# A change to a kernel

A Trainium2 kernel in raw Bass. Each change is traced through the code before it is run; then its result is given, and at the end why.

## The inputs

From the reference program:

~~~python
D_MODEL = 1024
BATCH = 1
SEQ = 128
DEPTH = 2
DEC_BATCH = 1
DEC_SEQ = 512
PAST_LEN = 128
GRID_W = 64
D_SSM = 1024
HEAD_DIM_SSM = 64
N_HEADS_SSM = D_SSM // HEAD_DIM_SSM
N_GROUPS_SSM = 4
D_STATE = 128
D_CONV = 5
SSD_CHUNK = 128
CONV_DIM = D_SSM + 2 * N_GROUPS_SSM * D_STATE
D_GMLP = 1024
N_GROUPS_GMLP = 8
GMLP_GROUP_DIM = D_GMLP // N_GROUPS_GMLP
GMLP_CHUNK = 128
IN_SIZES = (CONV_DIM, D_SSM, 2 * N_HEADS_SSM, D_GMLP, D_GMLP, D_GMLP, D_MODEL, D_MODEL)
D_IN = CONV_DIM + D_SSM + 2 * N_HEADS_SSM + 3 * D_GMLP + 2 * D_MODEL
EPS = 1e-6
kernel_name = 'hybrid_ssd_gmlp_diffusion_step'
_drawn_inputs = setup_inputs
def setup_inputs(seed: int = 0) -> dict:
    key = jax.random.key(seed)
    ks = jax.random.split(key, 24)
    nrm = jax.random.normal
    f32 = jnp.float32
    dt_lo = CONV_DIM + D_SSM
    dt_hi = dt_lo + 2 * N_HEADS_SSM
    w_in = nrm(ks[5], (DEPTH, D_MODEL, D_IN), f32) * D_MODEL ** -0.5
    w_in = w_in.at[:, :, dt_lo:dt_hi].multiply(0.1)
    dt_init = jnp.exp(jax.random.uniform(ks[8], (DEPTH, 2, N_HEADS_SSM), f32,
                                         np.log(1e-3), np.log(1e-1)))
    dt_bias = dt_init + jnp.log(-jnp.expm1(-dt_init))
    return {
        'x_prompt': nrm(ks[0], (BATCH, SEQ, D_MODEL), f32),
        'x_sample': nrm(ks[1], (DEC_BATCH, DEC_SEQ, D_MODEL), f32),
        'state_ssm': 0.5 * nrm(ks[2], (DEC_BATCH, DEPTH, 2, N_HEADS_SSM, HEAD_DIM_SSM, D_STATE), f32),
        'c': nrm(ks[3], (DEC_BATCH, D_MODEL), f32),
        'c_ctx': nrm(ks[4], (D_MODEL,), f32),
        'w_ada': nrm(ks[6], (DEPTH, D_MODEL, 3 * D_MODEL), f32) * 0.5 * D_MODEL ** -0.5,
        'b_ada': 0.01 * nrm(ks[7], (DEPTH, 3 * D_MODEL), f32),
        'norm_w': 1.0 + 0.1 * nrm(ks[9], (DEPTH, D_MODEL), f32),
        'w_in': w_in,
        'conv_w': nrm(ks[10], (DEPTH, D_CONV, CONV_DIM), f32) * D_CONV ** -0.5,
        'conv_b': 0.01 * nrm(ks[11], (DEPTH, CONV_DIM), f32),
        'dt_bias': dt_bias,
        'a_log': jnp.log(jax.random.uniform(ks[12], (DEPTH, 2, N_HEADS_SSM), f32, 1.0, 16.0)),
        'd_skip': 1.0 + 0.1 * nrm(ks[13], (DEPTH, N_HEADS_SSM), f32),
        'ssm_norm_w': 1.0 + 0.1 * nrm(ks[14], (DEPTH, D_SSM), f32),
        'w_out_m': nrm(ks[15], (DEPTH, D_SSM, D_MODEL), f32) * D_SSM ** -0.5,
        'sgu_ln_w': 1.0 + 0.1 * nrm(ks[16], (DEPTH, D_GMLP), f32),
        'sgu_ln_b': 0.1 * nrm(ks[17], (DEPTH, D_GMLP), f32),
        'w_sp': nrm(ks[18], (DEPTH, N_GROUPS_GMLP, GMLP_CHUNK, GMLP_CHUNK), f32) * GMLP_CHUNK ** -0.5,
        'b_sp': 1.0 + 0.1 * nrm(ks[19], (DEPTH, N_GROUPS_GMLP, GMLP_CHUNK), f32),
        'w_out_g': nrm(ks[20], (DEPTH, D_GMLP, D_MODEL), f32) * D_GMLP ** -0.5,
        'w_out': nrm(ks[21], (DEPTH, D_MODEL, D_MODEL), f32) * D_MODEL ** -0.5,
        'final_norm_w': 1.0 + 0.1 * nrm(ks[22], (D_MODEL,), f32),
    }
def setup_inputs(seed=0):
    import zlib
    import numpy as np
    out = dict(_drawn_inputs(seed))
    spreads = {}
    factors = {'conv_b': 2.886,
     'd_skip': 12.576,
     'sgu_ln_w': 5.518,
     'sgu_ln_b': 4.897,
     'b_sp': 5.325,
     'ssm_norm_w': 2.768}
    for name, (base, spread) in spreads.items():
        noise = np.random.default_rng([zlib.crc32(name.encode()), seed]).standard_normal(out[name].shape)
        drawn = base * np.exp(spread * noise) if base else spread * noise
        out[name] = __import__('jax').numpy.asarray(drawn.astype(out[name].dtype))
    for name, factor in factors.items():
        out[name] = (out[name] * factor).astype(out[name].dtype)
    return out
~~~

## The kernel

This version passes the check below. Parts that the changes do not touch are left out, as marked.

~~~python
from contextlib import ExitStack
import concourse.bass as bass
from concourse import mybir
P = 128
DEPTH, DM = 2, 1024
KC = DM // P
CTX, LAT = 128, 512
TOK = CTX + LAT
HALF = TOK // 2
GW, GH = 64, LAT // 64
NCH = TOK // P
NH, HD, NG = 16, 64, 4
# ... lines 13 to 16 left out
CW = CTX + PAD + LAT
LAT0 = CTX + PAD
RAW = CW + 2 * PAD
PITCH = (RAW + 7) // 8 * 8
# ... lines 21 to 34 left out
DTG = 4
WQ = 4
KS = [k + KC // 2 * half for k in range(KC // 2) for half in (0, 1)]
# ... lines 38 to 42 left out
    for L in range(DEPTH):
# ... lines 44 to 103 left out
JOBS_FIRST = [(0, q, h) for q in (1, 0) for h in (0, 1)]
NF = len(JOBS_FIRST)
JOBS_LATER = [(0, 2, 0), (0, 2, 1)] + [(1, q, h) for q in (1, 0, 2) for h in (0, 1)]
# ... lines 107 to 132 left out
        self.eng, self.sem, self.n = eng, sem, 0
# ... lines 134 to 137 left out
    def wait(self, n=None):
# ... lines 139 to 142 left out
def build(nc, xT, wts, wada, cT, bada, normw, finalw, ssmw, convw, dtb, alog, dskip, lnw, lnb,
# ... lines 144 to 187 left out
    xr = place("xr", [P, KC, TOK], r_x)
# ... lines 189 to 191 left out
    p_hi = place("p_hi", [P, KC, TOK + 2], r_bc, F32R)
# ... lines 193 to 198 left out
    scp = place("scp", [P, KC, 32], r_t + 20 * PITCH)
# ... lines 200 to 227 left out
    ada_row = place("ada_row", [P, 2, 512], r_a1)
# ... lines 229 to 249 left out
    amul = new("amul", [P, DEPTH, 2, KC])
# ... lines 251 to 254 left out
    convw_sb = new("convw_sb", [P, DEPTH, NCONV, TAPS + 1])
    dtb_sb = new("dtb_sb", [P, DEPTH])
    ea = new("ea", [32, DEPTH])
    ea_bc = new("ea_bc", [P, DEPTH, 32])
    dskip_sb = new("dskip_sb", [P, DEPTH, NH])
    lnw_sb = new("lnw_sb", [P, DEPTH, KC])
    bst = new("bst", [P, NCH, 12])
    mv = new("mv", [P, NCH, 2])
    rv = new("rv", [P, NCH, 1])
    rst = new("rst", [P, 2, NCH])
    eps_sb = new("eps_sb", [P, 1])
    warm = new("warm", [P, 1])
    lnb_sb = new("lnb_sb", [P, KC])
    bsh = new("bsh", [P, RAWT + 1, 2])
    sel = new("sel", [P, 32])
    acc = [ctx.enter_context(nc.psum_tensor(f"acc{i}", [P, 2, 512], F32)) for i in range(2)]
    X = [ctx.enter_context(nc.psum_tensor(f"X{i}", [P, 512], F32)) for i in range(4)]
    def sem(name):
        return ctx.enter_context(nc.semaphore(name))
    w_landed, w_half = [sem("w_landed0"), sem("w_landed1")], [sem("w_half0"), sem("w_half1")]
    w_split, tile_done, w_go = sem("w_split"), sem("tile_done"), sem("w_go")
    acc_free = [sem("acc_free0"), sem("acc_free1")]
    consts_in, consts_made, x_in = sem("consts_in"), sem("consts_made"), sem("x_in")
    norm_in, x_part = sem("norm_in"), [sem(f"x_part{i}") for i in range(KC // 2 - 1)]
    again_in = sem("again_in")
    x_stored, out_done, wsp_in = sem("x_stored"), sem("out_done"), sem("wsp_in")
    st_in, st_stored = sem("st_in"), sem("st_stored")
# ... lines 282 to 287 stand in the diff
    root_ready, rstd_ready, rbc_ready = sem("root_ready"), sem("rstd_ready"), sem("rbc_ready")
    hpre_ready, hhi_ready, h_ready = sem("hpre_ready"), sem("hhi_ready"), sem("h_ready")
    dte_arg, dte_ready = sem("dte_arg"), sem("dte_ready")
    dtu_ready, dtl_ready = sem("dtu_ready"), sem("dtl_ready")
    ea_ready, hrows_ready = sem("ea_ready"), sem("hrows_ready")
    tmT_ready, tm_ready, cum_mm = sem("tmT_ready"), sem("tm_ready"), sem("cum_mm")
    cum_stored, cum_in = sem("cum_stored"), [sem("cum_in0"), sem("cum_in1")]
    cumT_mm, cum_ready, ex_arg, ex_ready = sem("cumT_mm"), sem("cum_ready"), sem("ex_arg"), sem("ex_ready")
    pads_ready, cv_ready, cvt_ready, conv_done = sem("pads_ready"), sem("cv_ready"), sem("cvt_ready"), sem("conv_done")
    xs_in, xt_done, ln_ready = [sem("xs_in0"), sem("xs_in1")], sem("xt_done"), sem("ln_ready")
    bt_ready, xw_ready, s_mm, s_out = sem("bt_ready"), sem("xw_ready"), sem("s_mm"), sem("s_out")
    bs_stored, bs_in = [sem(f"bs_stored{g}") for g in range(NG)], [sem(f"bs_in{g}") for g in range(NG)]
    scan_done, vvar, vroot = sem("scan_done"), sem("vvar"), sem("vroot")
    fbg_ready, t_ready, d_ready, e_ready = sem("fbg_ready"), sem("t_ready"), sem("d_ready"), sem("e_ready")
    gm_ready, gb_ready = sem("gm_ready"), sem("gb_ready")
    m_ready, y_out = sem("m_ready"), sem("y_out")
    zt_ready = sem("zt_ready")
    wsphi_ready, wsplo_ready = sem("wsphi_ready"), sem("wsplo_ready")
    pbb_mm, pbb_ready, sp_mm, sp_used = sem("pbb_mm"), sem("pbb_ready"), sem("sp_mm"), sem("sp_used")
    ya_ready, yghi_ready, yg_ready = sem("ya_ready"), sem("yghi_ready"), sem("yg_ready")
    y2_ready, ymhi_ready, ym_ready = sem("y2_ready"), sem("ymhi_ready"), sem("ym_ready")
    ry_ready, gt_ready, mg_ready, mhi_ready, mh_ready = sem("ry_ready"), sem("gt_ready"), sem("mg_ready"), sem("mhi_ready"), sem("mh_ready")
    amul_ready, rs_ready = sem("amul_ready"), sem("rs_ready")
    phi_ready, plo_ready, sh_ready = sem("phi_ready"), sem("plo_ready"), sem("sh_ready")
    dtrow_ready, raw_ready = sem("dtrow_ready"), sem("raw_ready")
    sel_ready, v_made, sums_made = sem("sel_ready"), sem("v_made"), sem("sums_made")
# ... lines 314 to 321 left out
    def ada_first(n):
        return ada_pre[n][:, :, :] if n < len(ada_pre) else ada_st[:, n - len(ada_pre), :, :]
    def job_rows(n):
        return acc[0][:, 0, :] if n == 0 else X[2][:, :]
# ... lines 326 to 332 left out
    def acc_of(t):
        return acc[ACC_USES[t][0]]
# ... lines 335 to 350 left out
    def store_y(eng, n):
        part, (k0, k1) = [(part, ks) for part in range(len(LAST)) for ks in LAST_KS[part]][n]
        rows = slice(P * LAST[part][0], P * LAST[part][1])
        eng.dma_start(yT[:, k0:k1, rows], xr[:, k0:k1, rows]).then_inc(out_done, 16)
    block = ctx.enter_context(nc.Block())
    @block.sync
    def _(sp):
# ... lines 358 to 366 left out
        def half_weight(t, half):
            cols = slice(4 * P * half, 4 * P * (half + 1))
            sp.dma_start(w_st[:, t, cols], wts[weight_at(t), :, cols]).then_inc((w_half, w_landed)[half][t], 16)
        def ada(n):
            if n >= 2:
                sp.wait_ge(ada_used, n - 1)
            L, q, hf = JOBS_LATER[n // 4]
            sp.dma_start(ada_st[:, n % 2, :, :], wada[L, q, hf, n % 4, :, :, :]).then_inc(ada_in[n % 2], 16)
        def dt_weight(L):
            sp.dma_start(dtw[:, :, :], wts[L * (N_TILES), :, :].rearrange("p (k n) -> p k n", n=P)[:, :, 0:32])\
                .then_inc(dtw_in, 16)
        def b_gather(L, g):
            sp.wait_ge(tile_done, L * NT + RAWT)
            if g == 3:
                sp.wait_ge(bt_ready, NG * L + 1)
            sp.wait_ge(bs_stored[g], 32 * (L + 1))
            src = bs_dram[g, :, :, :].rearrange("c (b f) (q t) -> q f (c b) t", f=32, t=32)
            for q in range(4):
                sp.dma_start(bs[g][32 * q:32 * (q + 1), :, :, :].rearrange("p c b t -> p (c b) t"), src[q])\
                    .then_inc(bs_in[g], 16)
        def x_gather(L, j):
            if j >= 2:
                sp.wait_ge(xt_done, 8 * L + j - 1)
            else:
                sp.wait_ge(bt_ready, NG * (L + 1))
            sp.wait_ge(xs_stored[j % 2], 32 * (KC // 2 * L + j // 2 + 1))
            src = xs_dram[j, :, :, :].rearrange("c (b f) (q t) -> q f (c b) t", f=32, t=32)
            for q in range(4):
                sp.dma_start(xs[j % 2][32 * q:32 * (q + 1), :, :, :].rearrange("p c b t -> p (c b) t"), src[q])\
                    .then_inc(xs_in[j % 2], 16)
            sp.dma_start(xf_dram[:, j, 0:CTX], xo[:, j % 2, 0:CTX]).then_inc(xf_stored[j % 2], 16)
            sp.dma_start(xf_dram[:, j, CTX:TOK], xo[:, j % 2, LAT0:LAT0 + LAT]).then_inc(xf_stored[j % 2], 16)
        def load_consts():
            for dst, src in ((convw_sb, convw), (dtb_sb, dtb), (finalw_sb, finalw), (ssmw_sb, ssmw),
                             (dskip_sb, dskip), (lnw_sb, lnw)):
                dst = dst[0:32] if dst is dtb_sb else dst[:]
                sp.dma_start(dst, src).then_inc(consts_in, 16)
# ... lines 404 to 410 stand in the diff
        sp.dma_start(c_sb[:, :, :], cT).then_inc(c_in, 16)
        first_ada(0)
        sp.dma_start(bada_sb[:, :, :], bada).then_inc(norm_in, 16)
        sp.dma_start(normw_sb[:, :, :], normw).then_inc(norm_in, 16)
        sp.dma_start(ea[:, :], alog).then_inc(norm_in, 16)
        half_weight(0, 0)
        first_x(0)
        first_x(1)
        half_weight(1, 0)
        first_ada(1)
        first_x(2)
        dt_weight(0)
        half_weight(0, 1)
        half_weight(1, 1)
        first_x(3)
        first_ada(2)
        sp.wait_ge(w_split, FIRST_SPLIT[0][-1])
        weight(2, 0)
        first_ada(3)
        sp.wait_ge(row_mm, 2)
        for t in range(RAWT):
            sp.dma_start(w_again[:, t, :], wts[weight_at(t), :, :]).then_inc(again_in, 16)
        load_consts()
        for t in range(3, DEPTH * NT):
            L, p = divmod(t, NT)
            sp.wait_ge(w_split, WQ * (t - 1))
            weight(t, t % 2)
# ... lines 438 to 441 left out
            if p == XG_LAST + 1:
                for half in xf_stored:
                    sp.wait_ge(half, 32 * KC // 2 * (L + 1))
# ... lines 445 to 451 left out
            if p == T_ZM + 1:
                sp.wait_ge(tile_done, L * NT + T_ZM)
                for half in xf_stored:
                    sp.wait_ge(half, 32 * KC // 2 * (L + 1))
                for i, k in enumerate((slice(0, KC // 2), slice(KC // 2, KC))):
                    sp.dma_start(xf[:, k, :], xf_dram[:, k, :]).then_inc(xf_in[i], 16)
            if p == T_ZM + 5:
                sp.wait_ge(tile_done, L * NT + T_ZM)
                for half in mga_out:
                    sp.wait_ge(half, 16 * KC // 2 * (L + 1))
# ... lines 462 to 477 left out
    def _(pool):
# ... lines 479 to 504 left out
        for half in range(2):
            for slot in range(2):
                pool.wait_ge((w_half, w_landed)[half][slot], 16)
                for n in range(2):
                    cols = slice(2 * P * (2 * half + n), 2 * P * (2 * half + n + 1))
                    nc.gpsimd.tensor_copy(w_hi[:, slot, cols], w_st[:, slot, cols]).then_inc(s_pool, 1)
                for n in range(2):
                    cols = slice(2 * P * (2 * half + n), 2 * P * (2 * half + n + 1))
# ... lines 513 to 525 left out
    def _(pe):
        mm = nc.tensor.matmul
# ... lines 528 to 531 left out
        def v_tile(t, part, ready=None, hooks=()):
# ... lines 533 to 543 left out
            for i in range(VKS):
# ... lines 545 to 549 left out
                for c, out in outs:
# ... lines 551 to 556 left out
                    for n, (w, x) in enumerate(((w_hi, h_hi), (w_lo, h_hi), (w_hi, h_lo))):
                        last = mm(out.rearrange("p (t n) -> p t n", t=VT), x[:, k, P * c:P * (c + 1)],
# ... lines 559 to 577 left out
        def chunk(t, k, hi, lo, ready=None, more=0, passes=range(3)):
            a, s, cols = acc_of(t), t % 2, slice(k * P, (k + 1) * P)
            split_in(t, k)
            for n in passes:
# ... lines 582 to 584 left out
                for hf in range(2):
                    n1 = HALF + hf * more
                    last = mm(a[:, hf, 0:n1], w[:, s, cols], x[:, k, hf * HALF:hf * HALF + n1],
                              start=(k == 0 and n == 0), stop=(k == KC - 1 and n == 2))
            return last
        def dt_part(L, half):
            sums = dt_sums(L)
            if half == 0 and L > 0:
                acc_ready(("dt", L))
            pe.wait_ge(dts_ready, 2 * L + half + 1)
            for hf, at, n, v in ((0, 0, CTX, 0), (0, CTX, HALF - CTX, 1), (1, 0, HALF, 1)):
                for j in range(DTG):
                    k = DTG * half + j
                    mm(sums[hf][32 * j:32 * j + 32, at:at + n], dts[:, k, v, :], xr[:, k, hf * HALF + at:hf * HALF + at + n],
                       start=(half == 0 and at == 0), stop=(half == 1 and hf == 0 and at > 0))
        def dt_shift(L):
            sums = dt_sums(L)
            for k in range(KC):
                j = k % DTG
                last = mm(sums[2][32 * j:32 * j + 32, :], dtw[:, k, :], mods[:, 3 * L, :, k],
                          start=False, stop=(k >= DTG))
            last.then_inc(dt_done, 1)
        def tile_shift(t, half):
            for k in range(KC // 2 * half, KC // 2 * (half + 1)):
                for b in range(4):
                    mm(TILE_SHIFT[32 * b:32 * b + 32, t, :], w_again[:, t, P * k + 32 * b:P * k + 32 * (b + 1)],
                       mods[:, 0, :, k], start=False, stop=False)
        def opening():
            ready = (phi_ready, plo_ready, 0)
            def chunks(*tk):
                for t, k in tk:
                    last = chunk(t, k, p_hi, p_lo, ready)
                return last
            def shifts(half):
                pe.wait_ge(job_read, 3 + half)
                for t in range(RAWT):
                    tile_shift(t, half)
            for passes in (range(2), range(2, 3)):
                for k in range(2):
                    chunk(0, k, p_hi, p_lo, ready, passes=passes)
            chunks((1, 0), (1, 1), (0, 2))
            first_mm(1)
            chunks((1, 2))
            first_tp(1)
            chunks((0, 3), (1, 3))
            dt_part(0, 0)
            keep_pace(1, X[0])
            chunks((0, 4), (0, 5), (1, 4))
            pe.wait_ge(x_in, 16)
            dt_part(0, 1)
            stat_mm(0)
            first_mm(2, range(DTG))
            stat_bc(0)
            chunks((0, 6))
            chunks((0, 7)).then_inc(tile_done, 1)
            first_mm(2, range(DTG, KC))
            chunks((1, 5))
            first_tp(2)
            chunks((1, 6))
            chunks((1, 7)).then_inc(tile_done, 1)
            def first_shifts():
                pe.wait_ge(again_in, 16 * RAWT)
                shifts(0)
            def last_shifts():
                shifts(1)
                dt_shift(0)
            tile(2, p_hi, p_lo, ready=ready,
                 hooks=[(2, lambda: first_mm(3)), (4, lambda: first_tp(3)), (6, first_shifts), (8, last_shifts)])
        def job_mm(n):
            pe.wait_ge(sums_made, n)
            pe.wait_ge(job_read, NF + n - 1)
            sums = job_part[:, :, :].rearrange("p v (j b) -> p b v j", b=4)
            for b in range(4):
                last = mm(X[2][32 * b:32 * b + 32, 0:8].rearrange("p (v j) -> p v j", v=2), sel[:, :], sums[:, b, :, :],
                          start=True, stop=True)
            last.then_inc(ada_mm, 1)
        def keep_pace(n, bank=acc[0][:, 1, :]):
            for _ in range(n):
                mm(bank[:, 0:2 * P], ident[:, :], tri[:, :, :].rearrange("p d n -> p (d n)"), start=True, stop=True)
        def first_mm(n, ks=range(KC)):
            pe.wait_ge(sc_ready, 1)
            at = 4 * n
            if n >= 1:
                pe.wait_ge(job_read, n)
            for k in ks:
                j = k % DTG
                if j == 0:
                    pe.wait_ge(pre_in[(at + k // 2) // 2], 32)
                last = mm(job_rows(n)[32 * j:32 * j + 32, :], scp[:, k, :], ada_first(at + k // 2)[:, k % 2, :],
# ... lines 674 to 684 stand in the diff
            last.then_inc(ada_mm, 1)
        def tokens(rows, c, b):
            return rows[:, P * c + 32 * b:P * c + 32 * (b + 1)]
        def stat_mm(n):
            pe.wait_ge(ssq_ready, n + 1)
            for c in range(NCH):
                for b in range(4):
                    last = mm(X[0][32 * b:32 * b + 32, c:c + 1], tokens(ssq, c, b), ones[:, 0:1], start=True, stop=True)
            last.then_inc(stat_ready, 1)
        def last_tiles(t, hi, lo):
            for part, (c0, c1) in enumerate(LAST):
                rows = slice(P * c0, P * c1)
                for j in range(2):
                    a, s = acc_of(t + j), (t + j) % 2
                    if part == 0:
                        acc_ready(t + j)
                    for at, k in enumerate(KS):
                        if part == 0:
                            split_in(t + j, k)
                        cols = slice(k * P, (k + 1) * P)
                        for n, (w, x) in enumerate(((w_hi, hi), (w_lo, hi), (w_hi, lo))):
                            last = mm(a[:, part, 0:P * (c1 - c0)], w[:, s, cols], x[:, k, rows],
                                      start=(k == 0 and n == 0), stop=(k == KC - 1 and n == 2))
                        if (part, j, at) == (1, 0, 5):
                            first_sums(0)
                        if (part, j, at) == (1, 1, 6):
# ... lines 711 to 716 left out
        def first_sums(part):
            pe.wait_ge(ssq_ready, 2 * DEPTH + 1 + part)
            for c in range(*LAST[part]):
                for b in range(4):
                    last = mm(X[3 * part][32 * b:32 * b + 32, c:c + 1], tokens(ssq, c, b), ones[:, 0:1],
# ... lines 722 to 724 left out
        def last_sums(part):
            pe.wait_ge(sq_ready, 8 * 2 * DEPTH + KC + 2 * part)
            for c in range(*LAST[part]):
                for b in range(4):
                    last = mm(X[3 * part][32 * b:32 * b + 32, c:c + 1], tokens(c_buf[3], c, b), ones[:, 0:1],
# ... lines 730 to 743 left out
        def dt_transposes(L):
            pe.wait_ge(dtrow_ready, L + 1)
            for c in range(NCH):
                for b in range(4):
                    last = mm(X[2][32 * b:32 * b + 32, 32 * c:32 * (c + 1)], tokens(c_buf[0], c, b), sel[:, :],
                              start=True, stop=True)
            if L == 0:
                pe.wait_ge(hrows_ready, 1)
                for b in range(4):
                    last = mm(X[2][32 * b:32 * b + 32, 32 * NCH:32 * (NCH + 4)], ones[:, 0:32],
                              hrows[:, :, :].rearrange("p l h -> p (l h)"), start=True, stop=True)
            last.then_inc(tmT_ready, 1)
        def dt_cums2(L):
            pe.wait_ge(tm_ready, L + 1)
            pe.wait_ge(v_made, 2 * L + 1)
            for cols, w, terms in ((slice(0, 80), tri[:, 0, :], tm[:, :, 32:48]),
                                   (slice(80, 160), tri[:, 1, :], tm[:, :, 48:64]),
                                   (slice(160, 320), ones[:, :], tm[:, :, 32:64])):
                for b in range(4):
                    mm(X[3][32 * b:32 * b + 32, cols], tokens(w, 0, b), terms, start=True, stop=True)
            for c in range(NCH):
                rows = xcols((X[2], X[3][:, 320:320 + P]), c)
                for at, d, mask in ((0, 0, tri[:, 0, :]), (32, 1, tri[:, 1, :]), (64, 1, maskb[:, :])):
                    last = mm(rows[at:at + NH, :], tm[:, c, 32 + NH * d:32 + NH * (d + 1)], mask,
                              start=True, stop=True)
            last.then_inc(cum_mm, 1)
        def a_burst(L, a):
# ... lines 771 to 777 left out
            cols = slice(0, GC) if c == 1 else slice(GC, 2 * GC) if c == NCH - 1 else slice(0, 2 * GC)
            mm(X[3][:, cols], bt[g][:, c, :], xw[:, s, :, :, :].rearrange("p d h w -> p (d h w)")[:, cols],
               start=True, stop=True).then_inc(s_mm, 1)
        def b_burst(L, b):
# ... lines 782 to 784 left out
            if b >= 2:
# ... lines 786 to 791 left out
                if c > 0:
                    cg = bc[:, 4 + g, off:off + P]
                    for d in range(2):
                        for i in range(2):
                            cols = slice(g * GC + P * i, g * GC + P * (i + 1))
                            last = mm(X[u % 2][:, d * GC + P * i:d * GC + P * (i + 1)],
                                      states[2 * (c - 1) + d][:, cols], cg, start=True, stop=True)
            if b < NU:
# ... lines 800 to 805 left out
                last = mm(X[2][:, 0:P], bc[:, g, off:off + P], bc[:, 4 + g, off:off + P], start=True, stop=True)
            if b >= 3 and b % 2 == 1:
                pe.wait_ge(m_ready, base + b - 1)
                for s, u in enumerate((b - 3, b - 2)):
                    c, g = B_UNITS[u]
                    for h in range(HPG):
                        i, e = divmod(h, 2)
                        last = mm(X[3][HD * e:HD * (e + 1), GC * s + P * i:GC * s + P * (i + 1)],
                                  x_tok[:, c, g * GC + h * HD:g * GC + (h + 1) * HD], mmat[:, s, h, :],
                                  start=True, stop=True)
            last.then_inc(fbg_ready, 1)
        def pbb_products(L):
            pe.wait_ge(wsp_in, 48 * (L + 1))
            pe.wait_ge(wsphi_ready, L + 1)
            pe.wait_ge(wsplo_ready, L + 1)
            pe.wait_ge(v_made, 2 * (L + 1))
            for i in range(2):
                for w in (wsp_hi, wsp_lo):
                    last = mm(X[i][:, :], ones_r[:, :], w[:, 4 * i:4 * i + 4, :].rearrange("p g n -> p (g n)"),
                              start=w is wsp_hi, stop=w is wsp_lo)
            last.then_inc(pbb_mm, 1)
        def spatial(L, g):
            if g == 0:
                pe.wait_ge(ln_ready, NCH * (L + 1))
                pe.wait_ge(pbb_ready, L + 1)
            else:
                pe.wait_ge(sp_used, 8 * L + g)
            for c in range(NCH):
                last = mm(xcols((X[0], X[1]), c), v_tok[:, g, c, :], wsp_sb[:, g, :],
                          start=True, stop=True)
            last.then_inc(sp_mm, 1)
        pe.wait_ge(consts_made, 1)
# ... lines 838 to 848 stand in the diff
            def stand(what, n):
                return lambda: {"a": lambda: a_burst(L, n),
                                "pbb": lambda: pbb_products(L),
                                "sp": lambda: spatial(L, n), "b": lambda: b_burst(L, n)}[what]()
            def within(p):
                return [(k, stand(what, n)) for k, what, n in stands(p)]
            if L == 0:
                opening()
            else:
                pe.wait_ge(sh_ready, 2 * L)
                tile(T0, p_hi, p_lo, ready=(phi_ready, plo_ready, L), more=2,
                     hooks=[(4, lambda: stat_mm(2 * L)), (6, lambda: stat_bc(2 * L))])
                for half in range(2):
                    dt_part(L, half)
                dt_shift(L)
            for p in range(1 if L > 0 else RAWT, T_G):
                hooks = within(p)
                if p == (RAWT if L == 0 else 1):
                    hooks = [(6, lambda: dt_transposes(L))]
                raw_rows = p < RAWT
                rows, more = ((p_hi, p_lo), 2) if raw_rows else (h, 0)
                ready = (hhi_ready, h_ready, L) if RAWT <= p < RAWT + 3 else None
                if p in V_AT:
                    v_tile(T0 + p, V_AT.index(p) % VT, hooks=hooks, ready=ready)
                else:
                    tile(T0 + p, *rows, ready=ready, hooks=hooks, more=more)
# ... lines 875 to 902 left out
    def _(act):
        own = Chain(act, s_act)
        A = nc.scalar.activation
        def free(t, ins):
            ins.then_inc(acc_free[ACC_USES[t][0]], 1)
        def pieces(a, dst_ctx, dst_lat, L):
            n0 = (HALF - CTX) // GW
# ... lines 910 to 913 left out
            return [(dst_ctx, a[:, 0, 0:CTX]),
                    (lat[:, 0:n0, :], a[:, 0, CTX:HALF].rearrange("p (r w) -> p r w", w=GW)),
                    (lat[:, n0:GH, :], a[:, 1, 0:HALF].rearrange("p (r w) -> p r w", w=GW))]
        def root(n):
            act.wait_ge(stat_ready, n + 1)
            A(rst[:, 0, :], X[0][:, 0:NCH], ACT.Sqrt, scale=1.0 / DM, bias=eps_sb[:, 0:1]).then_inc(root_ready, 1)
        def rs_copy(n):
            act.wait_ge(rbc_ready, n + 1)
            lat, ctx_rows = bc_banks(n)
            A(c_buf[4][:, CTX:TOK], lat[:, :], ACT.Copy)
            A(c_buf[4][:, 0:CTX], ctx_rows[:, 0:P], ACT.Copy).then_inc(rs_ready, 1)
        def warm_root():
            own.link(A(warm[:, :], eps_sb[:, :], ACT.Sqrt))
        def square(n, k, src):
            if k >= 2:
                act.wait_ge(sq_used, sq_base(n) + k - 1)
            elif n > 0:
                act.wait_ge(stat_ready, n)
            A(c_buf[2 + k % 2][:, :], src, ACT.Square).then_inc(sq_ready, 1)
        def final_weight(k, rows):
            A(xr[:, k, rows], xr[:, k, rows], ACT.Copy, scale=finalw_sb[:, k:k + 1]).then_inc(fw_ready, 1)
        act.wait_ge(c_in, 16)
        A(sc[:, 0, :, :], c_sb[:, :, :], ACT.Tanh, scale=0.5).then_inc(ct_ready, 1)
        act.wait_ge(consts_made, 1)
        warm_root()
        def row_copy(n):
# ... lines 940 to 946 stand in the diff
                last = A(p_hi[:, k, cols], xr[:, k, cols], ACT.Copy, scale=amul[:, 0, v, k:k + 1])
            last.then_inc(phi_ready, 1)
        row_copy(0)
        for k in range(KC // 2):
            if k % 2 == 0:
                act.wait_ge(x_part[k // 2], 16)
            first_p(k)
        for k in range(KC // 2):
            square(0, k, xr[:, k, :])
        act.wait_ge(x_part[2], 16)
        square(0, 4, xr[:, 4, :])
        row_copy(1)
        square(0, 5, xr[:, 5, :])
        first_p(4)
        first_p(5)
        act.wait_ge(x_in, 16)
        square(0, 6, xr[:, 6, :])
        square(0, 7, xr[:, 7, :])
        first_p(6)
        first_p(7)
        root(0)
        rs_copy(0)
        row_copy(2)
        for L in range(DEPTH):
            T0 = L * NT
            def h_high(k):
                act.wait_ge(hpre_ready, 8 * L + k + 1)
                for v, cols in ((0, slice(0, CTX)), (1, slice(CTX, TOK))):
                    last = A(h_hi[:, k, cols], h_pre[:, k, cols], ACT.Identity, bias=mods[:, 3 * L, v, k:k + 1])
# ... lines 976 to 982 left out
            def raw_row(i):
                r = raw[:, i % 2, :]
                return r[:, PAD:PAD + CTX], r[:, PAD + LAT0:PAD + LAT0 + LAT]
            dt_row = c_buf[0][:, 0:CTX], c_buf[0][:, CTX:TOK]
# ... lines 987 to 991 left out
            if L == 0:
# ... lines 993 to 1006 left out
                A(bsh[:, 0:RAWT, :], TILE_SHIFT, ACT.Copy)
                for hf in range(2):
                    last = A(c_buf[0][:, hf * HALF:(hf + 1) * HALF], sums[hf], ACT.Copy)
# ... lines 1010 to 1025 left out
            def a_copies(a):
# ... lines 1027 to 1029 left out
                cols = slice(g * GC, (g + 1) * GC)
                if c == 0:
                    if g > 0 or L > 0:
                        act.wait_ge(st_stored, 32 * (NG * L + g))
                    A(ctx_st[:, :], X[3][:, :], ACT.Copy).then_inc(s_out, 1)
# ... lines 1035 to 1038 left out
                else:
                    if c < NCH - 1:
                        last = A(states[2 * c][:, cols], X[3][:, 0:GC], ACT.Copy)
                    if c > 1:
                        last = A(states[2 * (c - 2) + 1][:, cols], X[3][:, GC:2 * GC], ACT.Copy)
                    last.then_inc(s_out, 1)
            def b_store(g):
                act.wait_ge(conv_done, NCONV * L + 1 + g)
                act.dma_start(bs_dram[g, 0, :, :], bc[:, g, 0:CTX]).then_inc(bs_stored[g], 16)
                act.dma_start(bs_dram[g, 1:NCH, :, :].rearrange("c p n -> p c n"),
                              bc[:, g, LAT0:LAT0 + LAT].rearrange("p (c n) -> p c n", n=P)).then_inc(bs_stored[g], 16)
            def x_store(j):
                act.wait_ge(conv_done, NCONV * L + 9 + j)
                act.dma_start(xs_dram[j, 0, :, :], xo[:, j % 2, 0:CTX]).then_inc(xs_stored[j % 2], 16)
# ... lines 1053 to 1064 left out
            for p in range(T_UZ):
# ... lines 1066 to 1068 left out
                if p in V_AT:
                    j, part = divmod(V_AT.index(p), VT)
                    if part == VT - 1:
                        g = slice(VT * j, VT * (j + 1))
# ... lines 1073 to 1099 left out
                for dst, src in pieces(acc_of(t), *raw_row(i), L):
                    last = A(dst, src, ACT.Copy)
# ... lines 1102 to 1104 left out
                if i == 7:
# ... lines 1106 to 1111 left out
                    for rows in (slice(0, NH), slice(64, 64 + NH)):
# ... lines 1113 to 1141 left out
            for what, n in order_act():
# ... lines 1143 to 1146 left out
                elif what == "wsphi":
                    act.wait_ge(wsp_in, 48 * (L + 1))
                    A(ones_r[:, :], ones[:, :], ACT.Copy)
                    A(wsp_hi[:, :, :], wsp_sb[:, :, :], ACT.Copy).then_inc(wsphi_ready, 1)
# ... lines 1151 to 1153 left out
                elif what == "yghi":
                    act.wait_ge(ya_ready, 8 * L + n + 1)
                    A(yg_hi[:, n, :], c_buf[4][:, :], ACT.Copy).then_inc(yghi_ready, 1)
# ... lines 1157 to 1180 left out
                else:
# ... lines 1182 to 1187 left out
                    if n < NU:
# ... lines 1189 to 1202 left out
                        for h in range(HPG):
                            j = NH + HPG * g + h
                            last = A(gdt[:, n % 2, h, :], gm[:, n % 2, 1, :], ACT.Copy, scale=tm[:, c, j:j + 1])
# ... lines 1206 to 1209 left out
            for j in range(8):
# ... lines 1211 to 1216 left out
                A(ym_hi[:, j, :], c_buf[1][:, :], ACT.Copy, scale=ssmw_sb[:, L, j:j + 1]).then_inc(ymhi_ready, 1)
            act.dma_start(xr[:, :, :], xT if L == 0 else x_mid).then_inc(x_in, 16)
            def merge_hi(k):
                act.wait_ge(mg_ready, 8 * L + k + 1)
                A(mh_hi[:, k, :], mg[:, k, :], ACT.Copy).then_inc(mhi_ready, 1)
            for j in range(8):
# ... lines 1223 to 1234 left out
                if j == 1:
                    act.wait_ge(rbc_ready, 2 * L + 2)
                    A(c_buf[2][:, CTX:TOK], X[0][:, :], ACT.Copy, scale=0.5)
                    A(c_buf[2][:, 0:CTX], X[1][:, 0:P], ACT.Copy, scale=0.5).then_inc(ry_ready, 1)
# ... lines 1239 to 1241 left out
            for j in range(8):
                if L == DEPTH - 1 and j == 7:
                    continue
                if L == DEPTH - 1 and j == 6:
                    act.wait_ge(sq_used, sq_base(2 * DEPTH) + KC - 2)
                    for part, (c0, c1) in enumerate(LAST):
                        rows = slice(P * c0, P * c1)
                        for i in range(2):
                            n = 2 * part + i
                            act.wait_ge(last_out, n + 1)
                            A(c_buf[2 + i][:, rows], xr[:, j + i, rows], ACT.Square).then_inc(sq_ready, 1)
# ... lines 1253 to 1262 left out
                square(2 * L + 2, j, xr[:, j, :])
                if L == DEPTH - 1:
                    act.wait_ge(sq_ready, 8 * 2 * DEPTH + j + 1)
                    final_weight(j, slice(0, TOK))
                if L < DEPTH - 1:
                    act.wait_ge(amul_ready, L + 3)
                    for v, cols in ((0, slice(0, CTX)), (1, slice(CTX, TOK))):
                        last = A(p_hi[:, j, cols], xr[:, j, cols], ACT.Copy, scale=amul[:, L + 1, v, j:j + 1])
                    last.then_inc(phi_ready, 1)
                    if j == 6:
                        act.wait_ge(job_read, 10)
                        A(p_hi[:, :, TOK:TOK + 2], mods[:, 3 * (L + 1), :, :].rearrange("p v k -> p k v"), ACT.Copy)\
                            .then_inc(sh_ready, 1)
            if L < DEPTH - 1:
                act.dma_start(x_mid, xr[:, :, :]).then_inc(x_stored, 16)
    @block.vector
    def _(dve):
        own = Chain(dve, s_dve)
        TT, STT, TS = nc.vector.tensor_tensor, nc.vector.scalar_tensor_tensor, nc.vector.tensor_scalar
# ... lines 1282 to 1285 left out
        def ada(n):
# ... lines 1287 to 1293 left out
            for kk in range(2):
                k = 2 * part + kk
                for v in range(2):
                    o, w, s = ada_acc[job % 2][:, v, :], src[:, kk, :], sc[:, 1, k, v:v + 1]
                    ins = TS(o, w, s, None, ALU.mult) if k == 0 else \
# ... lines 1299 to 1315 left out
        def job_out(n):
            L, q, hf = (JOBS_FIRST + JOBS_LATER)[n]
            dve.wait_ge(ada_mm, n + 1)
            cols = slice(4 * hf, 4 * hf + 4)
# ... lines 1320 to 1323 left out
            if q == 1 and (n < NF or hf == 1):
                k0, k1 = (4 * hf, 4 * hf + 4) if n < NF else (0, KC)
                STT(out=amul[:, L, :, k0:k1], in0=mods[:, 3 * L + 1, :, k0:k1], scalar=1.0,
                    in1=normw_sb[:, L, k0:k1].unsqueeze(1).broadcast_to([P, 2, k1 - k0]),
                    op0=ALU.add, op1=ALU.mult).then_inc(amul_ready, 1)
                dve.wait_ge(amul_ready, hf + 1 if n < NF else 3)
        def add_square(n, k):
            dve.wait_ge(sq_ready, 8 * n + k + 1)
            src = c_buf[2 + k % 2][:, :]
            ins = nc.vector.tensor_copy(ssq[:, :], src) if k == 0 else TT(ssq[:, :], ssq[:, :], src, ALU.add)
            if k < KC - 1:
                ins.then_inc(sq_used, 1)
                dve.wait_ge(sq_used, sq_base(n) + k + 1)
            else:
                ins.then_inc(ssq_ready, 1)
        def rstd(n):
            dve.wait_ge(root_ready, n + 1)
            nc.vector.reciprocal(rst[:, 1, :], rst[:, 0, :]).then_inc(rstd_ready, 1)
        dve.wait_ge(consts_made, 1)
        nc.vector.tensor_reduce(sel[:, :], ident[:, :].rearrange("p (j r) -> p r j", r=32), AXX, ALU.add)\
            .then_inc(sel_ready, 1)
        for at in (32, 64):
            own.mark(nc.vector.memset(dtb_sb[at:2 * at, :], 0.0))
        own.mark(nc.vector.memset(scp[:, :, :], 0.0))
        dve.wait_ge(ct_ready, 1)
        own.link(STT(out=sc[:, 1, :, :], in0=sc[:, 0, :, :], scalar=1.0, in1=c_sb[:, :, :], op0=ALU.add, op1=ALU.mult))
        own.link(TS(sc[:, 1, :, :], sc[:, 1, :, :], 0.5, None, ALU.mult))
        nc.vector.tensor_copy(scp[:, :, 0:2], sc[:, 1, :, :]).then_inc(sc_ready, 1)
        def first_low(k):
            dve.wait_ge(phi_ready, k + 1)
            for v, cols in ((0, slice(0, CTX)), (1, slice(CTX, TOK))):
# ... lines 1355 to 1360 stand in the diff
            first_low(k)
        for k in range(KC // 2):
            add_square(0, k)
        def dt_scaled(L, k0, k1):
            dve.wait_ge(dtw_in, 16 * (L + 1))
            for v in range(2):
                last = TT(dts[:, k0:k1, v, :], dtw[:, k0:k1, :], per_head(amul[:, L, v, k0:k1], 32), ALU.mult)
            last.then_inc(dts_ready, (k1 - k0) // DTG)
        add_square(0, 4)
        dt_scaled(0, 0, DTG)
        job_out(1)
        add_square(0, 5)
        first_low(4)
        first_low(5)
        dt_scaled(0, DTG, KC)
        add_square(0, 6)
        add_square(0, 7)
        first_low(6)
        rstd(0)
        first_low(7)
        for at in (32, 64):
            nc.vector.memset(hrows[at:2 * at, 2:4, :], 0.0)
        for L in range(DEPTH):
            T0 = L * NT
            for at in (0, PAD + CTX, RAW - PAD):
                last = nc.vector.memset(raw[:, :, at:at + PAD], 0.0)
            last.then_inc(pads_ready, 1)
            SEG = ((0, slice(0, CTX), X[1][:, 0:CTX]), (1, slice(CTX, TOK), X[0][:, 0:LAT]))
            if L == 0:
                SEG = ((0, slice(0, CTX), c_buf[4][:, 0:CTX]), SEG[1])
# ... lines 1391 to 1396 left out
            def before(k):
                for v, cols, r in SEG:
                    last = STT(out=h_pre[:, k, cols], in0=xr[:, k, cols], scalar=amul[:, L, v, k:k + 1],
                               in1=r, op0=ALU.mult, op1=ALU.mult)
                last.then_inc(hpre_ready, 1)
            def unscaled(p):
# ... lines 1403 to 1408 left out
                if p == "dt":
                    TS(bsh[:, RAWT, :], cols, dtb_sb[:, L:L + 1], None, ALU.add)
# ... lines 1411 to 1419 left out
            if L == 0:
# ... lines 1421 to 1435 left out
                for d in range(DEPTH):
                    TS(hrows[0:32, 2 + d, :], ident[0:32, 0:32], ea[:, d:d + 1], None, ALU.mult)
                dve.wait_ge(dtrow_ready, 1)
                for v in range(2):
                    last = TS(hrows[:, v, :], sel[:, :], bsh[:, RAWT, v:v + 1], None, ALU.mult)
                last.then_inc(hrows_ready, 1)
                dve.wait_ge(consts_in, 16 * 6)
                own.link(TS(convw_sb[:, :, :, :], convw_sb[:, :, :, :], 0.5, None, ALU.mult))
# ... lines 1444 to 1473 left out
            def dt_plus():
                dve.wait_ge(dte_ready, L + 1)
                TS(u, e, 1.0, None, ALU.add).then_inc(dtu_ready, 1)
# ... lines 1477 to 1487 left out
            def decay_args():
# ... lines 1489 to 1492 left out
                TS(ncf[:, :, :], cf, -1.0, None, ALU.mult)
# ... lines 1494 to 1498 left out
            def cum_rows():
                for at, sign in ((0, 1.0), (32, -1.0), (64, 1.0)):
                    rows = slice(at, at + NH)
                    TS(cum_t[rows, P:TOK], X[2][rows, :], sign, None, ALU.mult)
                    last = TS(cum_t[rows, 0:P], X[3][rows, 320:320 + P], sign, None, ALU.mult)
# ... lines 1504 to 1529 left out
            for i in range(NCONV):
# ... lines 1531 to 1537 left out
                own.link(TS(o, r[:, PAD:PAD + CW], w[:, PAD:PAD + 1], w[:, TAPS:TAPS + 1], ALU.mult, ALU.add))
# ... lines 1539 to 1590 left out
            def sgu(j):
# ... lines 1592 to 1598 left out
                STT(out=c_buf[4][:, CTX:TOK].rearrange("p (c n) -> p c n", n=P),
                    in0=X[0][:, :].rearrange("p (c n) -> p c n", n=P), scalar=lnw_sb[:, L, j:j + 1],
                    in1=pbb[:, j, :].unsqueeze(1).broadcast_to([P, NCH - 1, P]), op0=ALU.mult, op1=ALU.add)
                STT(out=c_buf[4][:, 0:CTX], in0=X[1][:, 0:P], scalar=lnw_sb[:, L, j:j + 1], in1=pbb[:, j, :],
# ... lines 1603 to 1658 left out
            for what, n in order_dve():
                if what == "a":
                    a_unit(n)
                elif what == "bn":
                    if n == 0:
                        dve.wait_ge(v_made, 2 * (L + 1))
                    for hf in range(2):
                        ins = nc.vector.bn_stats(bst[:, n, 6 * hf:6 * hf + 6], v_tok[:, 4 * hf:4 * hf + 4, n, :])
# ... lines 1667 to 1685 left out
                elif what == "ln":
                    TS(v_tok[:, :, n, :], v_tok[:, :, n, :], mv[:, n, 0:1], rv[:, n, 0:1], ALU.subtract, ALU.mult)\
# ... lines 1688 to 1733 left out
            for j in range(8):
# ... lines 1735 to 1750 left out
                else:
                    z = c_buf[1][:, 0:CTX]
                    STT(out=z, in0=y[:, 0:CTX], scalar=0.5, in1=z, op0=ALU.mult, op1=ALU.mult)
                    z = c_buf[1][:, CTX:TOK].rearrange("p (r w) -> p r w", w=GW)
                    STT(out=z, in0=y[:, CTX:TOK].rearrange("p (w r) -> p r w", r=GH), scalar=0.5, in1=z,
# ... lines 1756 to 1791 left out
            for j in range(8):
# ... lines 1793 to 1797 left out
                for v, cols, src in ((0, slice(0, CTX), acc_of(t)[:, 0, 0:CTX]),
                                     (1, slice(CTX, n0), acc_of(t)[:, 0, CTX:HALF]),
                                     (1, slice(n0, TOK), acc_of(t)[:, 1, 0:HALF])):
                    last = STT(out=xr[:, j, cols], in0=src, scalar=mods[:, 3 * L + 2, v, j:j + 1],
                               in1=xr[:, j, cols], op0=ALU.mult, op1=ALU.add)
# ... lines 1803 to 1809 left out
                if L < DEPTH - 1:
                    dve.wait_ge(phi_ready, 8 * (L + 1) + j + 1)
                    for v, cols in ((0, slice(0, CTX)), (1, slice(CTX, TOK))):
                        last = STT(out=p_lo[:, j, cols], in0=xr[:, j, cols], scalar=amul[:, L + 1, v, j:j + 1],
                                   in1=f(p_hi[:, j, cols]), op0=ALU.mult, op1=ALU.subtract)
                    last.then_inc(plo_ready, 1)
                    if j == 6:
                        dve.wait_ge(sh_ready, 2 * L + 1)
                        TT(p_lo[:, :, TOK:TOK + 2], mods[:, 3 * (L + 1), :, :].rearrange("p v k -> p k v"),
                           f(p_hi[:, :, TOK:TOK + 2]), ALU.subtract).then_inc(sh_ready, 1)
                        dt_scaled(L + 1, 0, KC)
        t = DEPTH * NT - 2
        def last_evac(j, v, part, cols):
            n, at = cols.stop - cols.start, cols.start - P * LAST[part][0]
            k = KC - 2 + j
            return STT(out=xr[:, k, cols], in0=acc_of(t + j)[:, part, at:at + n],
                       scalar=mods[:, 3 * DEPTH - 1, v, k:k + 1], in1=xr[:, k, cols], op0=ALU.mult, op1=ALU.add)
# ... lines 1827 to 1830 left out
        def last_scale(part, n):
            (c0, c1), (k0, k1) = LAST[part], LAST_KS[part][n]
            rows = slice(P * c0, P * c1)
            dve.wait_ge(fw_ready, k1 if k1 <= KC - 2 else k1 + 2 * part)
            TT(xr[:, k0:k1, rows], xr[:, k0:k1, rows],
               X[1 + part][:, 0:P * (c1 - c0)].unsqueeze(1).broadcast_to([P, k1 - k0, P * (c1 - c0)]), ALU.mult)\
                .then_inc(fin_ready, 1)
        def last_add(part, i):
            rows = slice(P * LAST[part][0], P * LAST[part][1])
# ... lines 1840 to 1843 left out
        for j in range(2):
            dve.wait_ge(last_half, j + 1)
            last_evac(j, 0, 0, slice(0, CTX))
            last_evac(j, 1, 0, slice(CTX, 3 * P)).then_inc(last_out, 1)
# ... lines 1848 to 1850 left out
        last_evac(0, 1, 1, slice(3 * P, TOK)).then_inc(last_out, 1)
# ... lines 1852 to 1857 left out
        last_evac(1, 1, 1, slice(3 * P, TOK)).then_inc(last_out, 1)
# ... lines 1859 to 1865 left out
def kernel(**inputs):
# ... lines 1867 to 1872 left out
        L, _, n = w.shape
# ... lines 1874 to 1888 left out
    wada = a["w_ada"].reshape(DEPTH, 4, 2, P, 3, 2, 512).transpose(0, 4, 5, 1, 3, 2, 6)
# ... lines 1890 to 1894 left out
    ins = {
        "xT": xT, "wts": wts, "wada": wada,
# ... lines 1897 to 1915 left out
    return (np.ascontiguousarray(y[None, :CTX]), np.ascontiguousarray(y[None, CTX:]), np.ascontiguousarray(new))
~~~

## The check

Each version is built for the chip and then run in the instruction-level simulator with its race detector on. The run must end, and the outputs must be finite and agree with the reference within bounds. A version can fail by a data race, a semaphore race, a deadlock, NaN or inf, wrong values, a read of memory that it has not written, or a refusal by the build. The simulator fills memory that was never written with NaN and refuses most reads of bytes that still belong to an earlier tile.

## Change 1, to the kernel above

~~~diff
--- before.py
+++ after.py
@@ -282,6 +282,7 @@
     ada_in = [sem("ada_in0"), sem("ada_in1")]
     ada_used, ada_mm = sem("ada_used"), sem("ada_mm")
     pre_in = [sem(f"pre_in{i}") for i in range(2 * NF)]
+    piece_in, row_right = [sem(f"piece_in{i}") for i in range(2)], sem("row_right")
     row_mm, row_out, job_read = sem("row_mm"), sem("row_out"), sem("job_read")
     c_in, ct_ready, sc_ready = sem("c_in"), sem("ct_ready"), sem("sc_ready")
     sq_ready, sq_used, ssq_ready, stat_ready = sem("sq_ready"), sem("sq_used"), sem("ssq_ready"), sem("stat_ready")
@@ -404,7 +405,8 @@
         def first_ada(job):
             L, q, hf = JOBS_FIRST[job]
             for n in range(4 * job, 4 * job + 4):
-                sp.dma_start(ada_first(n), wada[L, q, hf, n % 4, :, :, :]).then_inc(pre_in[n // 2], 16)
+                sp.dma_start(ada_first(n), wada[L, q, hf, n % 4, :, :, :])\
+                    .then_inc(piece_in[n - 2] if n in (2, 3) else pre_in[n // 2], 16)
         def first_x(i):
             k = slice(2 * i, 2 * i + 2)
             sp.dma_start(xr[:, k, :], xT[:, k, :]).then_inc(x_part[i] if i < len(x_part) else x_in, 16)
@@ -674,11 +676,22 @@
                           start=(k < DTG), stop=(k >= DTG))
             if k == KC - 1:
                 last.then_inc(row_mm, 1)
+        def first_piece(i):
+            pe.wait_ge(piece_in[i], 16)
+            for e in range(2):
+                for half in range(2):
+                    j, cols = 2 * e + half, slice(2 * P * half, 2 * P * (half + 1))
+                    last = mm(job_rows(0)[32 * j:32 * j + 32, cols], scp[:, DTG + 2 * i + e, :],
+                              ada_first(2 + i)[:, e, cols], start=False, stop=(i == 1))
+            if i == 1:
+                last.then_inc(row_mm, 1)
         def first_tp(n):
             pe.wait_ge(row_out, n + 1)
             if n > 0:
                 pe.wait_ge(job_read, n)
             for j in range(4):
+                if n == 0 and j == 2:
+                    pe.wait_ge(row_right, 1)
                 for b in range(4):
                     last = mm(X[2][32 * b:32 * b + 32, 0:8].rearrange("p (v j) -> p j v", v=2)[:, j, :],
                               tokens(ada_row[:, n % 2, :], j, b), sel[:, 0:2], start=True, stop=True)
@@ -838,11 +851,12 @@
         pe.wait_ge(sel_ready, 1)
         keep_pace(4)
         first_mm(0, range(DTG))
+        first_piece(0)
         keep_pace(1)
-        first_mm(0, range(DTG, KC))
+        first_piece(1)
         keep_pace(2)
         first_tp(0)
-        keep_pace(4)
+        keep_pace(3)
         for L in range(DEPTH):
             T0 = L * NT
             h = (h_hi, h_lo)
@@ -940,7 +954,8 @@
             act.wait_ge(row_mm, n + 1)
             if n >= 2:
                 act.wait_ge(ada_mm, n - 1)
-            A(ada_row[:, n % 2, :], job_rows(n), ACT.Copy).then_inc(row_out, 1)
+            cols = slice(0, 2 * P if n == 0 else 4 * P)
+            A(ada_row[:, n % 2, cols], job_rows(n)[:, cols], ACT.Copy).then_inc(row_out, 1)
         def first_p(k):
             act.wait_ge(amul_ready, k // (KC // 2) + 1)
             for v, cols in ((0, slice(0, CTX)), (1, slice(CTX, TOK))):
@@ -1355,6 +1370,8 @@
                 last = STT(out=p_lo[:, k, cols], in0=xr[:, k, cols], scalar=amul[:, 0, v, k:k + 1],
                            in1=f(p_hi[:, k, cols]), op0=ALU.mult, op1=ALU.subtract)
             last.then_inc(plo_ready, 1)
+        dve.wait_ge(row_mm, 1)
+        nc.vector.tensor_copy(ada_row[:, 0, 2 * P:4 * P], acc[0][:, 0, 2 * P:4 * P]).then_inc(row_right, 1)
         dve.wait_ge(norm_in, 48)
         job_out(0)
         for k in range(KC // 2):
~~~

### Trace

1. The hunks, in order.
- Semaphores: adds `piece_in[0]`, `piece_in[1]`, `row_right`.
- `first_ada`: loads n = 2 and n = 3 increment `piece_in[0]` and `piece_in[1]` in place of `pre_in[1]`.
- `first_piece(i)`: four matmuls into `acc[0][:, 0, :]` (one PSUM bank), partitions 32j, columns 0:256 or 256:512, reading `scp` chunks 4..7 and `ada_first(2 + i)`; `row_mm` +1 at i = 1.
- `first_tp`: waits `row_right >= 1` at n = 0, j = 2.
- TensorE sequence: `first_piece(0)` and `first_piece(1)` replace `first_mm(0, range(DTG, KC))`; the last `keep_pace` goes from 4 to 3.
- `row_copy`: at n = 0 ScalarE copies only columns 0:256 into `ada_row[:, 0, 0:256]`.
- VectorE: waits `row_mm >= 1`, copies `acc[0][:, 0, 256:512]` into `ada_row[:, 0, 256:512]`, increments `row_right`.

2. DMA semaphores. NF = 4, so n runs 0..15 and `pre_in` has 8 entries. Job 0: n = 0, 1 bring `pre_in[0]` to 32; n = 2 brings `piece_in[0]` to 16; n = 3 brings `piece_in[1]` to 16. `first_mm(0, range(4))` has j == 0 only at k = 0: `pre_in[(0 + 0) // 2]`, 32, met by both loads. Does anything still wait on `pre_in[1]`, which now stays 0? Its waiter was k = 4 of job 0, index (0 + 2) // 2 = 1, and that call is removed. Job 1 waits on indices 2 and 3, job 3 on 6 and 7. Each `piece_in` carries one DMA and is waited at the full 16, so neither wait can pass early.

3. Waits lost with the removed call: `sc_ready >= 1` and `pre_in[1] >= 32`. The first is still made by `first_mm(0, range(DTG))` earlier on the same queue. The second is replaced by the two `piece_in` waits, each ahead of the reads of `ada_first(2)` and `ada_first(3)`.

4. Indices of `first_piece`. The old code paired `scp[:, k, :]` with `ada_first(k // 2)[:, k % 2, :]` and quadrant k % 4. New code, k = 4 + 2i + e:
- i = 0, e = 0: k = 4, buffer 2, slot 0; quadrant 0 columns 0:256, quadrant 1 columns 256:512.
- i = 0, e = 1: k = 5, buffer 2, slot 1; quadrant 2 columns 0:256, quadrant 3 columns 256:512.
- i = 1, e = 0: k = 6, buffer 3, slot 0; quadrants 0 and 1 as above.
- i = 1, e = 1: k = 7, buffer 3, slot 1; quadrants 2 and 3.
The pairing of k with buffer and slot is unchanged, and every k covers all 512 columns once. Shapes: stationary [128, 32], moving [128, 256], output [32, 256] at partitions 0, 32, 64, 96, inside one bank.

5. Accumulation. The matmuls k = 0..3 have `start=True`, each writing one quadrant over all 512 columns. The Trainium skill, "PSUM — Partial Sum Buffer", states that such a matmul clears the written-bits of the bank on its own quadrants only and then sets those of the columns it writes, and that a later matmul without the flag adds where the bit is set. All four quadrants therefore have all bits set, and the `start=False` pieces add. The `keep_pace` matmuls between them write `acc[0][:, 1, :]`, the second 512 fp32 of the row, a different bank, so they clear nothing here. Is the sum still right with chunks moved between quadrants? `sel[p, r]` is the sum over j of `ident[p, 32j + r]`, which is 1 where p % 32 == r; `first_tp` contracts `ada_row` over all 128 partitions against `sel[:, 0:2]` and thus adds the four quadrants. The total over k = 0..7 is the same for each column.

6. `row_mm` count. Job 0 increments it once, on the last matmul of `first_piece(1)`; matmuls complete in program order, so value 1 covers all twelve writes into the bank. Later jobs bring it to 2, 3, 4 as before, and `sp.wait_ge(row_mm, 2)` keeps its meaning.

7. `ada_row[:, 0, :]`, writers and first reads. `tokens(rows, j, b)` reads columns 128j + 32b. For j = 0, 1 these are 0:256, written by ScalarE and covered by `pe.wait_ge(row_out, 1)`. For j = 2, 3 they are 256:512, written by VectorE and covered by `pe.wait_ge(row_right, 1)`. The two SBUF writes are disjoint. The later overwrite in `row_copy(2)` waits `ada_mm >= 1`, raised by the last matmul of `first_tp(0)`, which follows the `row_right` wait. The VectorE copy is fp32 from PSUM to SBUF with one PSUM input, a legal form.

8. Cycle check. VectorE's new wait needs `row_mm >= 1`. TensorE reaches that after `consts_made`, `sel_ready`, `sc_ready`, `pre_in[0]` and `piece_in`; VectorE raises `sel_ready` and `sc_ready` before the new lines. `row_right` is raised before `job_out(0)` waits on `ada_mm >= 1`. No instruction waits on one behind it.

9. The two PSUM reads of `acc[0][:, 0, :]`. ScalarE: `act.wait_ge(row_mm, n + 1)` with n = 0, then `A(ada_row[:, 0, 0:256], job_rows(0)[:, 0:256], ACT.Copy)`. VectorE: `dve.wait_ge(row_mm, 1)`, then `tensor_copy(..., acc[0][:, 0, 2 * P:4 * P])`. Columns 0:256 are bytes 0..1023 and columns 256:512 bytes 1024..2047 of one 2 KiB bank; both reads span 128 partitions, all four quadrants. Is either ordered after the other?
- ScalarE before its copy waits on `c_in`, `consts_made`, `row_mm >= 1`; it never waits on `row_right` there.
- VectorE before its copy waits on `consts_made`, `ct_ready`, its own chain, `row_mm >= 1`. `ct_ready` comes from the Tanh, well before `row_copy(0)`. No wait on `row_out` precedes the copy.
- The first point that joins both is TensorE in `first_tp(0)`, after both reads.
Both are released by the same increment, and each engine has only short work ahead of it. The Trainium skill, "PSUM — Partial Sum Buffer", states that ScalarE and VectorE on one bank and quadrant at once collide, read against read and at disjoint columns too, with wrong data for the readers. This is an unordered pair of accesses to one bank, present on every schedule.

10. Reuse of the bank. Any TensorE write into `acc[0][:, 0, :]` in `opening()` is issued after `first_tp(0)`, hence after the `row_out` and `row_right` waits; both reads are complete by then. `job_out(0)` reads `X[2]` under `ada_mm >= 1`; its middle lines are left out. The shorter `keep_pace(3)` carries no semaphore and changes no value that is read.

11. Weighing. Semaphore counts, indices, accumulation bits and SBUF coverage all close. The one open fault is step 9: ScalarE and VectorE read the two halves of bank `acc[0][:, 0, :]` with only the shared `row_mm >= 1` wait and no order between them. It arises at the start of the run, before any value could go wrong. The forecast is a PSUM bank conflict reported as a data race.

Verdict before the run: it fails with a data race (chance of passing: 15 in 100).

### Result

The version failed with a data race.

~~~text
PsumBankConflict: PSUM bank conflict (core 0): Activation READ(acc0) and the earlier DVE READ(acc0) both use PSUM bank 0, partitions 0-31, and nothing orders them: the earlier instruction is DVE instruction #8 and engine Activation is only synchronized with DVE instructions through #7.
Prior Instruction I-14167 : DVE TensorCopy wait:S[row_mm]>=1 out=[dt.float32@ada_row_125_set+256:[[1024, 128], [1, 256]]] in=[dt.float32@acc0_set+256:[[1024, 128], [1, 256]]]  update:S[row_right]++1
Current Instruction I-12157 : ACT Activation wait:S[row_mm]>=1 out=[dt.float32@ada_row_125_set:[[1024, 128], [1, 256]]] in=[dt.float32@acc0_set:[[1024, 128], [1, 256]], 0, 1, 0] func=ActivationFunctionType.Copy  update:S[row_out]++1
~~~

## Trying a fix

Step 9 found it: DVE instruction #8, the `tensor_copy` of columns 256:512, and the Activation copy of columns 0:256 share bank 0 of `acc0`, released together by `row_mm >= 1`. One copy has to wait for the other; ScalarE already raises `row_out`, so VectorE can wait on that.

~~~diff
--- before.py
+++ after.py
@@ -1372,4 +1372,5 @@
             last.then_inc(plo_ready, 1)
         dve.wait_ge(row_mm, 1)
+        dve.wait_ge(row_out, 1)
         nc.vector.tensor_copy(ada_row[:, 0, 2 * P:4 * P], acc[0][:, 0, 2 * P:4 * P]).then_inc(row_right, 1)
         dve.wait_ge(norm_in, 48)
~~~

`row_out` reaches 1 only when ScalarE's copy is complete, so VectorE's read of the bank follows it. That copy waits on nothing behind the new wait, so no cycle forms. The next `row_out` increment comes from ScalarE after the counted one, so the count does not race. TensorE still joins both copies in `first_tp(0)`. The remaining risk is a second fault that the early stop hid, perhaps in the split accumulation; the trace makes that unlikely. Chance of passing: 90 in 100.

The patched version passed the check.

The pass confirms that the order from `row_out` removes the bank conflict and that no second fault stood behind it in the simulator; the patched version was not run on a chip. The patch cures the fault. It gives up the overlap of the two half-row copies and keeps the split copy, `first_piece` and `piece_in`. The kept `dve.wait_ge(row_mm, 1)` is now implied by the wait on `row_out`. ScalarE waiting on `row_right` would be another place to mend.

## Why change 1 failed

The deciding rule is in the Trainium skill, "PSUM — Partial Sum Buffer": two engines must not access one bank and quadrant at once, read against read and disjoint columns included. Before the change ScalarE alone made this copy, so no second reader existed. A chip could go wrong too wherever the two reads overlap in time, since that page reports error 1004 and wrong data for colliding readers.

The trace in hindsight. Step 9 decided it, and the result confirms its pair: the detector counts read against read at disjoint columns. Step 10 rested partly on left-out lines (the middle of `job_out`) and said so; step 9's list of ScalarE's waits omits its own chain in `warm_root()`, and the body of `Chain` is left out of the print. The patched version keeps `first_piece` and `piece_in`, which supports steps 2 to 6 in the simulator only. The trace named no second fault, and the run of the patched version showed none.

To carry over. When a change splits a PSUM evacuation between ScalarE and VectorE, work out the bank and quadrant of each part. Parts inside one 2 KiB bank and quadrant need a semaphore order between the two readers; a shared wait on the producing matmul does not give one. The same holds for any two of TensorE, ScalarE and VectorE, writes included.
